# A change to a kernel

A Trainium2 kernel in raw Bass. Each change is traced through the code before it is run; then its result is given, and at the end why.

## The inputs

From the reference program:

~~~python
D_MODEL = 1024
BATCH = 1
SEQ = 512
DEPTH = 2
GRID_W = 64
CTX_LEN = 256
D_FF = 4 * D_MODEL
N_MOD = 6
MLA_HEADS = 8
QK_NOPE = 64
QK_ROPE = 32
QK_DIM = QK_NOPE + QK_ROPE
V_DIM = 64
MLA_WIDTH = MLA_HEADS * V_DIM
Q_LORA = 256
KV_LORA = 128
AXIS_DIM = QK_ROPE // 2
ROPE_THETA = 10000.0
Q_BLOCK = 128
SM_SCALE = 1.0 / math.sqrt(QK_DIM)
CONF_WIDTH = 256
CONF_K = 31
SC_WIDTH = 256
SC_K = 3
MIX_WIDTH = MLA_WIDTH + CONF_WIDTH + SC_WIDTH
Q_END = Q_LORA
KV_START = Q_END
KV_END = KV_START + KV_LORA
ROPE_END = KV_END + QK_ROPE
CONF_END = ROPE_END + 2 * CONF_WIDTH
IN_WIDTH = CONF_END + 3 * SC_WIDTH
EPS = 1e-6
DN_HEADS = 4
DN_DK = 128
DN_DV = 128
DN_CONV = 4
DN_CHUNK = 64
DN_WIDTH = DN_HEADS * DN_DV
POOL_WINDOWS = (2, 4, 8, 16)
POOL_GROUP = 128
POOL_WIDTH = POOL_GROUP * len(POOL_WINDOWS)
SA_HEADS = 4
SA_HEAD_DIM = 128
SA_WIDTH = SA_HEADS * SA_HEAD_DIM
IDX_HEADS = 4
IDX_DIM = 64
TOPK_MAX = 256
NORM_EPS = 1e-6
N_BRANCH = 3
BRANCH_WIDTH = 512
def setup_inputs(seed=0):
    out = dict(first_inputs(seed))
    for name, value in second_inputs(seed + 1).items():
        if name != "x":
            out[name + "_2"] = value
    return out
def setup_inputs(seed=0):
    import zlib
    import numpy as np
    out = dict(_drawn_inputs(seed))
    spreads = {}
    factors = {'g_q': 7.514,
     'conf_dw_b': 5.848,
     'conf_ln_g': 3.876,
     'conf_ln_b': 8.0,
     'norm_g_2': 3.262,
     'gate_b_2': 8.0,
     'dn_onorm_2': 8.0,
     'q_norm_2': 8.0,
     'k_norm_2': 8.0}
    for name, (base, spread) in spreads.items():
        noise = np.random.default_rng([zlib.crc32(name.encode()), seed]).standard_normal(out[name].shape)
        drawn = base * np.exp(spread * noise) if base else spread * noise
        out[name] = jnp.asarray(drawn.astype(out[name].dtype))
    for name, factor in factors.items():
        out[name] = (out[name] * factor).astype(out[name].dtype)
    return out
~~~

## The kernel

This version passes the check below. Parts that the changes do not touch are left out, as marked.

~~~python
import math
from contextlib import ExitStack
from itertools import chain
import numpy as np
import concourse.bass as bass
from concourse import mybir
L = 2
NH, QD = 8, 96
BIG = 1.0e30
SMALL = -3.0e38
MARK = -3.3e38
SM1 = 1.0 / math.sqrt(96.0)
# ... lines 13 to 17 left out
IN2 = {"sm": [(2048, 2056), (5128, 5452)], "qa": [(0, 512)], "ka": [(512, 1024)], "va": [(1024, 1536)],
       "za": [(1536, 2048)], "ub": [(2056, 2568)], "zb": [(2568, 3080)], "qc": [(3080, 3592)],
# ... lines 20 to 136 left out
    def up(self, *events):
        self.n += 1
        for e in events:
            self.at[e] = self.n
        return 1
# ... lines 142 to 149 left out
    def wait_ge(self, sig, event):
        value = event if isinstance(event, int) else sig.at[event]
        if self.met.get(sig, 0) < value:
            self.met[sig] = value
            self.e.wait_ge(sig.h, value)
class Blank:
    def wait_ge(self, *a, **k):
        return self
    def then_inc(self, *a, **k):
        return self
# ... lines 160 to 162 left out
    def wait_ge(self, sig, event):
        return None
# ... lines 165 to 167 left out
def weave(main, side, rate, late=0.0, finish=True):
    due, left = -rate * late, True
    for gap in main:
        due += rate if gap is None else 0.0
        n = gap or 0
        while due >= 1.0:
            due -= 1.0
            n += 1
        while left and n:
            left = next(side, "end") != "end"
            n -= 1
        yield gap
    if finish and left:
        run(side)
def beside(main, side, at):
    for n, gap in enumerate(main, 1):
        for _ in range(at.count(n)):
            next(side, None)
        yield gap
    run(side)
# ... lines 188 to 204 left out
class Ctx:
# ... lines 206 to 310 left out
    def memory(self):
# ... lines 312 to 371 left out
        (self.M, self.SZ, self.WI, self.BE, self.GG, self.GX, self.GC, self.EA, self.SM), a = self.row(
# ... lines 373 to 385 left out
        (self.SZ1, self.YT, self.W1, self.W2), b = self.row(a, [[128, 4, 512], [128, 4, 528], [128, 528], [128, 528]])
# ... lines 387 to 398 left out
        (self.GT0,), d = self.row(b, [[128, 4, 512]])
# ... lines 400 to 427 left out
def pe_program(P, c):
# ... lines 429 to 462 left out
    def product_gemm(stage, mode, parts, T, w, tiles, ready, freed, banks=(0, 1, 2, 3), bs=None):
        aH, aL = parts
        bs = bs or range(T // 128 if mode == "TM" else w // 128)
        for kh, u in enumerate(c.of[stage]):
            c.use(("w", u))
            hi = c.hi(u).rearrange("p (k n) -> p k n", k=2)
            lo = c.lo(u).rearrange("p (k n) -> p k n", k=2)
            P.wait_ge(w_hi, ("cut", u))
            P.wait_ge(w_lo, ("cut", u))
            for k in range(2):
                kk = 2 * kh + k
                at = (kk + first_tile(stage)) % tiles
                for sig, event in ready(at):
                    P.wait_ge(sig, event)
                for b in bs:
                    if kk == 0:
                        opened(banks[b], freed(b))
                        c.where[(stage, b)] = banks[b]
                    for n, (wp, ap) in enumerate(((hi, aH), (hi, aL), (lo, aH))):
                        if mode == "TM":
                            out, lhs, rhs = c.BK[banks[b]][:, 0:w], ap[:, at, 128 * b:128 * b + 128], wp[:, k, :]
                        else:
                            out, lhs, rhs = c.BK[banks[b]][:, 0:T], wp[:, k, 128 * b:128 * b + 128], ap[:, at, 0:T]
                        m = p.matmul(out, lhs, rhs, start=kk == 0 and n == 0, stop=kk == tiles - 1 and n == 2)
                    done = [(stage, b)] if kk == tiles - 1 else []
                    if k == 1 and b == bs[-1]:
                        done += [("w", u)] + ([("end", stage)] if kk == tiles - 1 else [])
                    if done:
                        m.then_inc(gemm.h, gemm.up(*done))
                    if b % 2:
                        yield
# ... lines 494 to 774 left out
    def merged(n):
        nt = 2 if n[0] == "c" else 4
        def ready(k):
            c0 = k // 4 * 4
            return ((act, ("mh", n, c0, nt - 1)), (dve, ("ml", n, c0, nt - 1)))
        return ready
    def project(n):
        nt = 2 if n[0] == "c" else 4
        for h in range(2):
            yield from product_gemm(("wo", n, h), "TM", (c.AH, c.AL), 128 * nt, 512, 8, merged(n),
# ... lines 785 to 814 left out
    def chunk(i, n, D, turn_of):
# ... lines 816 to 820 left out
        P.wait_ge(dve, ("silu", i, "va", 3))
# ... lines 822 to 869 left out
            m.then_inc(product.h, product.up(("e", q, s)))
            B = bank(side, ("tt", q, s - 1), (act, ("TT", q, s - 1)), held=True)
            turn4(B, T, ("tt", q, s - 1))
            yield
            done(("e", q, s), ("tt", q, s - 1))
            B = bank(side, ("f", q, s), (dve, ("T", q, s) if s < 6 else ("TT", q, s)), held=True)
            P.wait_ge(dve, ("X", q, s))
            P.wait_ge(act, ("TT", q, s - 1))
            for h in range(4):
                if s < 6:
                    m = p.matmul(dense(B, h), TT[:, h, :], half(X, h, 0), start=True, stop=True)
                else:
                    m = p.matmul(dense(B, h), X[:, h, :], half(TT, h, 1), start=True, stop=True)
            m.then_inc(product.h, product.up(("f", q, s)))
            yield
            done(("f", q, s))
        B = bank(side, ("h1", q), (act, ("u", q)), held=True)
        P.wait_ge(dve, ("TT", q, 6))
        P.wait_ge(dve, ("vb", q))
        mm4(B, TT, vb, ("h1", q))
        B = bank(side, ("h2", q), (act, ("w", q)), held=True)
        P.wait_ge(pool, ("ke", q))
        mm4(B, Lm, TT, ("h2", q))
        yield
        done(("h1", q), ("h2", q))
        while turn_of[0] < n:
            yield
        B = bank(side, ("h3", q), (dve, ("vn", q)), held=True)
        P.wait_ge(act, ("w", q))
        P.wait_ge(dve, ("S", i, n - 1))
        mm4(B, X, c.ST, ("h3", q))
        yield
        done(("h3", q))
        B = bank(side, ("h4", q), (dve, ("on", q)), held=True)
        P.wait_ge(dve, ("qg", q))
        P.wait_ge(dve, ("vn", q))
        P.wait_ge(dve, ("A", q))
        for h in range(4):
            o = B[:, 128 * h:128 * h + 128]
            p.matmul(o, qT[:, h, :], c.ST[:, h, :], start=True, stop=False)
            m = p.matmul(o, AT[:, h, :], T[:, h, :], start=False, stop=True)
        m.then_inc(product.h, product.up(("h4", q)))
        C = bank(side, ("h5", q), (dve, ("S", i, n)), held=True)
        P.wait_ge(pool, ("kd", q))
        mm4(C, LT, T, ("h5", q))
# ... lines 915 to 920 stand in the diff
        yield
        done(("h6", q))
    def delta(i):
        yield from lanes(lambda n, D, turn_of: chunk(i, n, D, turn_of), c)
    def gates(i, n, h):
        yield from product_gemm(("gate", i, n, h), "FM", (c.AH, c.AL), 512, 512, 8, prepared(f"d{i}"),
                                lambda b: ((act, ("gate", i, n, h, b)),))
    def branch(i, n, h, parts):
        yield from product_gemm(("br", i, n, h), "FM", parts, 512, 512, 4,
                                lambda k: ((dve, ("brh", i, n, k)), (pool, ("brl", i, n, k))),
                                lambda b: ((dve, ("mrl", i, 4 * h + b) if n == 2 else ("brx", i, n, h, b)),),
                                banks=(4, 5, 6, 7) if n == 2 and h else (0, 1, 2, 3))
    def pool_part(i):
        ready = prepared(f"d{i}")
        A2 = (c.AH, c.AL)
        ring = [0, 1, 2, 3]
        yield from product_gemm(("ub", i), "FM", A2, 512, 512, 8, ready, lambda b: ((act, ("ub", i, b)),))
        yield from product_gemm(("zb", i), "FM", A2, 512, 512, 8, ready, lambda b: ((dve, ("zb", i, b)),))
        u, = c.of[("pw", i)]
        c.use(("w", u))
        P.wait_ge(c.s_of(u), ("raw", u))
        for b in range(4):
            B = bank(ring, ("pw", i, b), (dve, ("pw", i, b)))
            P.wait_ge(dve, ("pooled", i, b))
            p.matmul(B, c.raw(u)[:, 128 * b:128 * b + 128], c.YT[:, b, 16:528], start=True, stop=True).then_inc(
                product.h, product.up(("pw", i, b), *([("used", u)] if b == 3 else [])))
        for h in range(2):
            yield from gates(i, 1, h)
            yield from branch(i, 1, h, (c.YB_H, c.YB_L))
        for key in ("kc", "qc"):
            yield from product_gemm((key, i), "TM", A2, 512, 512, 8, ready, lambda b: ((act, ("tm", i, key, b)),))
    def delta_in(i):
        def stream(key):
            return product_gemm((key, i), "FM", (c.AH, c.AL), 512, 512, 8, prepared(f"d{i}"), lambda b: (
                (dve, ("za", i, b) if key == "za" else ("c4", i, key, b)),),
                banks=(4, 5, 6, 7) if key in ("qa", "va") else (0, 1, 2, 3))
        yield from stream("qa")
        ka = stream("ka")
        for _ in range(10):
            next(ka)
            yield
        index_in(i)
        yield from ka
        yield from stream("va")
        side[:] = [4, 5, 6, 7]
# ... lines 966 to 1041 left out
    def gate_part(i):
        for h in range(2):
            yield from gates(i, 0, h)
            yield from branch(i, 0, h, (c.YA_H, c.YA_L))
        yield from gates(i, 2, 0)
# ... lines 1047 to 1049 left out
    def layer(i, first):
# ... lines 1051 to 1065 left out
        yield from gates(i, 2, 1)
# ... lines 1067 to 1137 left out
def act_program(A, c):
# ... lines 1139 to 1155 left out
    def product_gemm(stage, nb, tiles, take, bs=None):
        for kh, u in enumerate(c.of[stage]):
            cut(u, {("cf", "c0"): (1, 1, 2, 2), ("zt", "c1"): (2, 2, 1, 0)}.get(stage, (AHEAD,) * 4)[kh])
            for k in range(2):
                for b in bs or range(nb):
                    if 2 * kh + k == tiles - 1:
                        take(b)
                    if b % 2:
                        yield
# ... lines 1165 to 1482 left out
    def chunk(i, n, D, turn_of):
# ... lines 1484 to 1493 left out
        yield
        A.wait_ge(product, ("d3", q))
        a.activation(T, h4(c.bank(("d3", q))), ACT.Copy).then_inc(act.h, act.up(("gr", q)))
        A.wait_ge(dve, ("gc", i))
        a.activation(s[:, 16:20], c.GC[:, n, :], ACT.Exp).then_inc(act.h, act.up(("eg", q)))
        A.wait_ge(pool, ("dg", q))
        a.activation(s[:, 20:24], s[:, 20:24], ACT.Exp).then_inc(act.h, act.up(("dg", q)))
        A.wait_ge(act, ("gr", q))
        a.activation(s[:, 24:28], T[:, :, 127], ACT.Exp).then_inc(act.h, act.up(("gl", q)))
        yield
        A.wait_ge(turned, ("d5", q))
        a.activation(kT, h4(c.bank(("d5", q))), ACT.Copy).then_inc(act.h, act.up(("kT", q)))
        A.wait_ge(turned, ("d6", q))
        a.activation(qT, h4(c.bank(("d6", q))), ACT.Copy).then_inc(act.h, act.up(("qT", q)))
        A.wait_ge(dve, ("lx", q))
        a.activation(X, X, ACT.Exp).then_inc(act.h, act.up(("lx", q)))
        yield
        A.wait_ge(dve, ("ax", q))
        a.activation(X, X, ACT.Exp).then_inc(act.h, act.up(("ax", q)))
        yield
        A.wait_ge(turned, ("d9", q))
        a.activation(LT, h4(c.bank(("d9", q))), ACT.Copy).then_inc(act.h, act.up(("LT", q)))
        A.wait_ge(dve, ("A", q))
        a.activation(X, T, ACT.Exp).then_inc(act.h, act.up(("qx", q)))
        yield
        for s in range(6):
            w = 1 << s
            def changed(ap):
                return ap.rearrange("p h (g t b) -> p h g t b", t=2, b=w)[:, :, :, 1, :] if s else ap
            yield
            A.wait_ge(turned, ("tt", q, s))
            a.activation(changed(TT), changed(h4(c.bank(("tt", q, s)))), ACT.Copy).then_inc(
                act.h, act.up(("TT", q, s)))
            yield
        yield
        A.wait_ge(product, ("h1", q))
        a.activation(T, h4(c.bank(("h1", q))), ACT.Copy).then_inc(act.h, act.up(("u", q)))
        A.wait_ge(product, ("h2", q))
        a.activation(X, h4(c.bank(("h2", q))), ACT.Copy).then_inc(act.h, act.up(("w", q)))
        while turn_of[0] < n:
            yield
        yield
        yield
        turn_of[0] = n + 1
        A.wait_ge(product, ("h4", q))
# ... lines 1539 to 1544 stand in the diff
        a.activation(c.EA[:, :], c.r2("a_log_2", i), ACT.Exp).then_inc(act.h, act.up(("ea", i)))
        A.wait_ge(dve, ("ga", i))
        a.activation(c.GX[:, :, :], c.GX[:, :, :], ACT.Exp).then_inc(act.h, act.up(("gexp", i)))
        A.wait_ge(act, ("gexp", i))
        a.activation(c.GX[:, :, :], c.GX[:, :, :], ACT.Ln, bias=1.0).then_inc(act.h, act.up(("gln", i)))
    def delta(i):
        yield from lanes(lambda n, D, turn_of: chunk(i, n, D, turn_of), c)
    def gates(i, n, h):
        GT = {0: c.GT0, 1: c.GT1, 2: (c.GT2a, c.GT2b)[h]}[n]
        def gate(b):
            if n == 0 and h == 0:
                A.wait_ge(dve, ("rot", i, "qc", 3))
            if n == 1 and h == 0:
# ... lines 1558 to 1563 stand in the diff
                         bias=c.hgb[:, i, at:at + 1]).then_inc(act.h, act.up(("gate", i, n, h, b)))
        yield from product_gemm(("gate", i, n, h), 4, 8, gate)
    def branch(i, n, h):
        def merged(b):
            if n == 2:
                A.wait_ge(gemm, ("end", ("gate", i, 2, 1)))
                A.wait_ge(dve, ("m", i, n, 4 * h + b))
                a.activation(c.AH[:, 4 * h + b, :], c.bank((("br", i, n, h), b)), ACT.Copy).then_inc(
                    act.h, act.up(("mrh", i, 4 * h + b)))
        yield from product_gemm(("br", i, n, h), 4, 4, merged)
    def half_silu(key, i, dst):
        def take(b):
            if key == "zc":
                A.wait_ge(dve, ("brh", i, 0, b))
                A.wait_ge(pool, ("brl", i, 0, b))
            A.wait_ge(gemm, ((key, i), b))
            a.activation(dst[:, b, :], c.bank(((key, i), b)), ACT.Tanh, scale=0.5).then_inc(
                act.h, act.up((key, i, b)))
        return take
    def pool_part(i):
        def ub(b):
            A.wait_ge(gemm, (("ub", i), b))
            a.activation(c.YT[:, b, 16:528], c.bank((("ub", i), b)), ACT.Copy).then_inc(act.h, act.up(("ub", i, b)))
        yield from product_gemm(("ub", i), 4, 8, ub)
        yield from product_gemm(("zb", i), 4, 8, half_silu("zb", i, c.SZ1))
        for h in range(2):
            yield from gates(i, 1, h)
            yield from branch(i, 1, h)
        yield from product_gemm(("kc", i), 4, 8, lambda b: tm(i, "kc", c.TMS[0], b))
        yield from weave(product_gemm(("qc", i), 4, 8, lambda b: tm(i, "qc", c.TMS[1], b)),
                         normed(i, "kc", c.TMS[0]), 1.0)
    def delta_in(i):
        def tap(key, b):
            n = ("qa", "ka", "va").index(key)
            w = c.c2("conv_w_2", i)[:, 16 * n + 4 * b + 3:16 * n + 4 * b + 4]
            A.wait_ge(dve, ("half", "conv_w_2", i))
            A.wait_ge(gemm, ((key, i), b))
            a.activation(c.F[n][:, b, :], c.bank(((key, i), b)), ACT.Copy, scale=w).then_inc(
                act.h, act.up(("u4", i, key, b)))
        def index():
            for n in range(3):
                A.wait_ge(turned, ("ix", i, n))
                a.activation(c.IQ[:, n, :] if n < 2 else c.IK[:, :], c.bank(("ix", i, n)), ACT.Copy).then_inc(
                    act.h, act.up(("ix", i, n)))
        def scores():
# ... lines 1609 to 1614 left out
        def convs(key):
            f = c.F[("qa", "ka", "va").index(key)]
            for b in range(4):
                yield
                A.wait_ge(dve, ("c4", i, key, b))
                if b >= 2:
                    A.wait_ge(dve, ("silu", i, key, b - 2))
                elif key != "qa":
                    A.wait_ge(dve, ("silu", i, "qa" if key == "ka" else "ka", b + 2))
# ... lines 1624 to 1640 left out
    def tm(i, key, TM, b):
        A.wait_ge(dve, ("brx", i, 1, 1, 3))
# ... lines 1643 to 1683 left out
    def gate_part(i):
        for h in range(2):
            yield from gates(i, 0, h)
            yield from branch(i, 0, h)
        yield from gates(i, 2, 0)
    def layer(i, first):
# ... lines 1690 to 1702 left out
        yield from gates(i, 2, 1)
# ... lines 1704 to 1760 left out
def dve_program(V, c):
# ... lines 1762 to 1764 left out
    def product_gemm(stage, nb, tiles, take, bs=None):
        for kh in range(len(c.of[stage])):
            for k in range(2):
                for b in bs or range(nb):
                    if 2 * kh + k == tiles - 1:
                        take(b)
                    if b % 2:
                        yield
# ... lines 1773 to 2197 left out
    def chunk(i, n, D, turn_of):
# ... lines 2199 to 2237 left out
        V.wait_ge(dve, ("qg", q))
        v.tensor_tensor(X, Lm, mask(lev[:, 0, :]), ALU.mult).then_inc(dve.h, dve.up(("l0", q)))
        V.wait_ge(dve, ("l0", q))
        v.tensor_tensor(T, mask(ident), X, ALU.subtract).then_inc(dve.h, dve.up(("T", q, 0)))
        yield
        for l in range(1, 7):
            w = 1 << l
            def parts4(ap, odd):
                return ap.rearrange("p h (g t b) -> p h g t b", t=2, b=w)[:, :, :, odd, :]
            def dense(o):
                return o[:, 0:256].rearrange("p (h g b) -> p h g b", h=4, b=w)
            yield
            msk = lev[:, l, :].rearrange("p (g t b) -> p g t b", t=2, b=w)[:, :, 0, :]
            V.wait_ge(product, ("e", q, l))
            if l == 6:
                V.wait_ge(pool, ("X0", q))
            v.tensor_tensor(parts4(X, 0), dense(c.bank(("e", q, l))),
                            msk.unsqueeze(1).to_broadcast([128, 4, 64 // w, w]), ALU.mult).then_inc(
                dve.h, dve.up(("X", q, l)))
            yield
            V.wait_ge(product, ("f", q, l))
            if l < 6:
                V.wait_ge(turned, ("tt", q, l - 1))
                v.tensor_tensor(parts4(T, 0), parts4(T, 0), dense(c.bank(("f", q, l))), ALU.subtract).then_inc(
                    dve.h, dve.up(("T", q, l)))
            else:
                v.tensor_tensor(parts4(TT, 1), parts4(TT, 1), dense(c.bank(("f", q, l))), ALU.subtract).then_inc(
                    dve.h, dve.up(("TT", q, l)))
        yield
        while turn_of[0] < n:
            yield
        yield
        V.wait_ge(product, ("h3", q))
        V.wait_ge(act, ("u", q))
        v.tensor_tensor(T, T, h4(c.bank(("h3", q))), ALU.subtract).then_inc(dve.h, dve.up(("vn", q)))
        yield
        V.wait_ge(act, ("gl", q))
        V.wait_ge(product, ("h4", q))
        v.tensor_tensor(St, St, bc(s[:, 24:28]), ALU.mult).then_inc(dve.h, dve.up(("sg", q)))
        V.wait_ge(product, ("h5", q))
        V.wait_ge(dve, ("sg", q))
        v.tensor_tensor(St, St, h4(c.bank(("h5", q))), ALU.add).then_inc(dve.h, dve.up(("S", i, n)))
        turn_of[0] = n + 1
        V.wait_ge(act, ("on", q))
        v.tensor_reduce(s[:, 28:32], X, AX.X, ALU.add).then_inc(dve.h, dve.up(("os", q)))
# ... lines 2283 to 2288 stand in the diff
        v.scalar_tensor_tensor(c.SZ[:, :, cs], h4(c.bank(("h6", q))), c.c2("dn_onorm_2", i)[:, 0:1], c.SZ[:, :, cs],
                               ALU.mult, ALU.mult).then_inc(dve.h, dve.up(("dn", q)))
        yield
    def decays(i):
        be, gg, gx = (x[:, :, :] for x in (c.BE, c.GG, c.GX))
        V.wait_ge(act, ("be", i))
        v.tensor_scalar(be, be, 0.5, 0.5, ALU.mult, ALU.add).then_inc(dve.h, dve.up(("be", i)))
        v.tensor_tensor(gg, c.SM[:, :, 4:8], c.r2("dt_bias_2", i).unsqueeze(1).to_broadcast([128, 4, 4]),
                        ALU.add).then_inc(dve.h, dve.up())
        V.wait_ge(dve, dve.n)
        v.tensor_scalar(gx, gg, -1.0, None, ALU.mult).then_inc(dve.h, dve.up())
        V.wait_ge(dve, dve.n)
        v.tensor_tensor(gx, gx, gg, ALU.min).then_inc(dve.h, dve.up(("ga", i)))
        V.wait_ge(act, ("gln", i))
        v.scalar_tensor_tensor(gg, gg, 0.0, gx, ALU.max, ALU.add).then_inc(dve.h, dve.up())
        V.wait_ge(dve, dve.n)
        v.tensor_tensor(gg, gg, c.EA[:, :].unsqueeze(1).to_broadcast([128, 4, 4]), ALU.mult).then_inc(
            dve.h, dve.up())
        V.wait_ge(dve, dve.n)
        v.tensor_scalar(gg, gg, -1.0, None, ALU.mult).then_inc(dve.h, dve.up(("gg", i)))
    def delta(i):
        v.memset(c.ST[:, :, :], 0.0).then_inc(dve.h, dve.up(("S", i, -1)))
        yield from lanes(lambda n, D, turn_of: chunk(i, n, D, turn_of), c)
    def gates(i, n, h):
        yield from product_gemm(("gate", i, n, h), 4, 8, lambda b: None)
    def branch(i, n, h):
        GT = {0: c.GT0, 1: c.GT1, 2: (c.GT2a, c.GT2b)[h]}[n]
        def take(b):
            def low(b):
                kk = 4 * h + b
                V.wait_ge(act, ("mrh", i, kk))
                v.tensor_tensor(c.AL[:, kk, :], c.bank((("br", i, n, h), b)), c.AH[:, kk, :].bitcast(F32),
                                ALU.subtract).then_inc(dve.h, dve.up(("mrl", i, kk)))
            m, B = c.M[:, 4 * h + b, :], c.bank((("br", i, n, h), b))
            V.wait_ge(gemm, (("br", i, n, h), b))
            V.wait_ge(act, ("gate", i, n, h, b))
            if n == 1:
                v.scalar_tensor_tensor(m, GT[:, b, :], 1.0, B, ALU.add, ALU.mult).then_inc(
                    dve.h, dve.up(("brx", i, n, h, b), ("m", i, n, 4 * h + b)))
# ... lines 2328 to 2338 stand in the diff
                V.wait_ge(dve, ("brx", i, n, h, b))
                v.tensor_tensor(B, B, m, ALU.add).then_inc(dve.h, dve.up(("m", i, n, 4 * h + b)))
                if b:
                    low(b - 1)
                if b == 3:
                    low(3)
        yield from product_gemm(("br", i, n, h), 4, 4, take)
    def silu(key, i, dst):
        def take(b):
            V.wait_ge(act, (key, i, b))
            v.scalar_tensor_tensor(dst[:, b, :], dst[:, b, :], 1.0, c.bank(((key, i), b)), ALU.add,
                                   ALU.mult).then_inc(dve.h, dve.up((key, i, b)))
        return take
    def to_branch(i, n, src, dst):
        for k in range(4):
            v.tensor_copy(dst[:, k, :], src[:, k, :]).then_inc(dve.h, dve.up(("brh", i, n, k)))
            yield
    def pool_part(i):
        def windows():
            P = c.con("pc").rearrange("p (g n) -> p g n", g=4)
            V.wait_ge(pool, ("pad", i))
            for b in range(4):
                U = c.YT[:, b, :]
                src, w = U, 1
                V.wait_ge(act, ("ub", i, b))
                for m in range(b + 1):
                    dst = (c.W1, c.W2)[m % 2]
                    V.wait_ge(dve, dve.n)
                    v.tensor_tensor(dst[:, 2 * w - 1:528], src[:, 2 * w - 1:528], src[:, w - 1:528 - w],
                                    ALU.add).then_inc(dve.h, dve.up())
                    src, w = dst, 2 * w
                    if m % 2:
                        yield
                V.wait_ge(dve, dve.n)
                v.scalar_tensor_tensor(U[:, 32:528], src[:, 32:528], 1.0 / w, U[:, 32:528], ALU.mult,
                                       ALU.subtract).then_inc(dve.h, dve.up())
                v.tensor_tensor(src[:, 16:32], src[:, 16:32], P[:, b, :], ALU.mult).then_inc(dve.h, dve.up())
                V.wait_ge(dve, dve.n)
                v.tensor_tensor(U[:, 16:32], src[:, 16:32], U[:, 16:32], ALU.subtract).then_inc(
# ... lines 2378 to 2384 stand in the diff
            v.scalar_tensor_tensor(c.SZ1[:, b, :], c.bank(("pw", i, b)), c.c2("pool_scale_2", i)[:, b:b + 1],
                                   c.SZ1[:, b, :], ALU.mult, ALU.mult).then_inc(dve.h, dve.up(("pw", i, b)))
        V.wait_ge(dve, ("pw", i, 3))
        yield from weave(gates(i, 1, 0), to_branch(i, 1, c.SZ1, c.YB_H), 0.5)
        yield from branch(i, 1, 0)
        yield from gates(i, 1, 1)
        yield from branch(i, 1, 1)
        yield from product_gemm(("kc", i), 4, 8, lambda b: None)
        yield from weave(product_gemm(("qc", i), 4, 8, lambda b: None), normed(i, "kc", c.TMS[0]), 1.0)
    def delta_in(i):
        cw = c.c2("conv_w_2", i).rearrange("p (c k) -> p c k", c=12)
        def convs(key):
            n = ("qa", "ka", "va").index(key)
            def silu(b):
                f = c.F[n][:, b, :]
                V.wait_ge(act, ("tq", i, key, b))
                v.scalar_tensor_tensor(f, c.TQ[b % 2][:, :], 1.0, f, ALU.add, ALU.mult).then_inc(
                    dve.h, dve.up(("silu", i, key, b)))
            for b in range(4):
                f, w, B = c.F[n][:, b, :], cw[:, 4 * n + b, :], c.bank(((key, i), b))
                V.wait_ge(dve, ("half", "conv_w_2", i))
                V.wait_ge(act, ("u4", i, key, b))
                for k in range(1, 4):
                    v.scalar_tensor_tensor(f[:, k:512], B[:, 0:512 - k], w[:, 3 - k:4 - k], f[:, k:512], ALU.mult,
                                           ALU.add).then_inc(dve.h, dve.up(("c4", i, key, b)))
                    V.wait_ge(dve, dve.n)
                yield
                if b:
                    silu(b - 1)
                if b == 3:
                    silu(3)
                yield
        def index():
            ric, ris = (c.con(w).rearrange("p (t n) -> p t n", t=4) for w in ("ric", "ris"))
            V.wait_ge(act, ("sm", i, 3))
            for t in range(4):
                w = c.SM[:, t, 8:328].rearrange("p (h n) -> p h n", h=5)
                rotate(w[:, :, 0:32], w[:, :, 32:64], w[:, :, 0:32], w[:, :, 32:64],
                       ric[:, t, :].unsqueeze(1).to_broadcast([128, 5, 32]),
                       ris[:, t, :].unsqueeze(1).to_broadcast([128, 5, 32]), [x[:, :, 0:32] for x in c.RT5],
                       ("irx", i, t), ("ir", i, t))
                yield
            v.tensor_scalar(c.WI[:, :, :], c.SM[:, :, 328:332], 1.0 / 16, None, ALU.mult).then_inc(
                dve.h, dve.up(("wi", i)))
        def scores():
# ... lines 2430 to 2453 left out
        za = weave(product_gemm(("za", i), 4, 8, silu("za", i, c.SZ)), convs("va"), 1.0)
# ... lines 2455 to 2490 left out
    def sparse_in(i):
# ... lines 2492 to 2495 left out
        yield from weave(product_gemm(("zc", i), 4, 8, silu("zc", i, c.SZ)), work, 0.72)
# ... lines 2497 to 2499 left out
            SC, cs = c.SEL[t][:, :], slice(128 * t, 128 * t + 128)
            V.wait_ge(dve, ("acc", i, t, 3))
            v.tensor_tensor(c.SEL[t][:, cs], c.SEL[t][:, cs], c.con("tri"), ALU.min).then_inc(dve.h, dve.up(("tri", i, t)))
            V.wait_ge(dve, ("tri", i, t))
            for n in range(16):
                if n:
                    V.wait_ge(dve, ("chosen", i, t))
                v.max(out=m8, in_=SC).then_inc(dve.h, dve.up())
                V.wait_ge(dve, dve.n)
                v.match_replace(out=SC, in_to_replace=m8, in_values=SC, imm_value=MARK).then_inc(
                    dve.h, dve.up(("chosen", i, t)))
                yield
            V.wait_ge(dve, ("chosen", i, t))
            v.tensor_scalar(SC, SC, -3.2e38, -BIG, ALU.is_gt, ALU.mult).then_inc(dve.h, dve.up(("bias", i, t)))
    def attend(i, t):
        nk, cs, bias = 128 * (t + 1), slice(128 * t, 128 * t + 128), c.SEL[t] if t else c.con("cb")
        for hp in range(2):
            q = (i, t, hp)
            mx, nm, rs, ri = (c.st2[:, 16 + 2 * j:18 + 2 * j] for j in range(4))
            for j in range(2):
                V.wait_ge(product, ("sl", q, j))
                if t:
                    V.wait_ge(dve, ("bias", i, t))
                if hp or t:
                    V.wait_ge(turned, ("sp", (i, t, 0) if hp else (i, t - 1, 1), 1))
                v.tensor_tensor(c.P2[:, j, 0:nk], c.bank(("sl", q, j))[:, 0:nk], bias[:, 0:nk], ALU.add).then_inc(
                    dve.h, dve.up(("sl", q, j)))
            V.wait_ge(dve, ("sl", q, 1))
            v.tensor_reduce(mx, c.P2[:, :, 0:nk], AX.X, ALU.max).then_inc(dve.h, dve.up(("mx", q)))
            V.wait_ge(dve, ("mx", q))
            v.tensor_scalar(nm, mx, -SM2, None, ALU.mult).then_inc(dve.h, dve.up(("nm", q)))
            yield
            yield
            V.wait_ge(act, ("sx", q, 1))
            v.reciprocal(ri, rs).then_inc(dve.h, dve.up(("ri", q)))
            yield
            V.wait_ge(product, ("so", q))
            V.wait_ge(dve, ("ri", q))
            if t:
                V.wait_ge(turned, ("sy", i, t - 1))
            v.tensor_tensor(c.O[:, 256 * hp:256 * hp + 256].rearrange("p (h n) -> p h n", h=2),
                            c.bank(("so", q))[:, 0:256].rearrange("p (h n) -> p h n", h=2),
                            ri.unsqueeze(2).to_broadcast([128, 2, 128]), ALU.mult).then_inc(dve.h, dve.up(("so", q)))
            yield
        V.wait_ge(turned, ("sy", i, t))
# ... lines 2545 to 2555 stand in the diff
            xs = c.X[:, b, 512 * h:512 * h + 512]
            V.wait_ge(gemm, (("wout", i, s), b))
            v.scalar_tensor_tensor(xs, c.bank((("wout", i, s), b)), 0.5, xs, ALU.mult, ALU.add).then_inc(
                dve.h, dve.up(("x", f"d{i}", h, b)))
        second = prep_pair(f"d{i}", 1)
        main = beside(weave(product_gemm(("sm", i, 0), 4, 8, lambda b: None, (0, 1)), first, 1.0), only(second, 3),
                      ((6, 7, 7), (5, 6, 7))[i])
        yield from beside(main, stream, (1, 2)) if i == 0 else main
        onward(second, 2)
        yield from weave(product_gemm(("sm", i, 1), 4, 8, lambda b: None, (2, 3)), second, 1.0)
        yield from delta_in(i)
        yield from weave(weave(pool_part(i), delta(i), 0.48), choose(i), 0.5)
        yield from sparse_in(i)
        yield from weave(gate_part(i), sparse(attend, i), 0.57)
        for t in range(4):
            V.wait_ge(dve, ("sy", i, t))
        run(to_branch(i, 2, c.SZ, c.YC_H))
        yield from gates(i, 2, 1)
        for h in range(2):
            yield from branch(i, 2, h)
        for h in range(3):
            last = product_gemm(("wout", i, h), 4, 8, lambda b: out(h, b), tokens(h))
            yield from beside(last, only(ahead[0], 5), AT_PAIR) if (i, h) == (0, 2) else last
    v.memset(c.PS[:, :], 0.0).then_inc(dve.h, dve.up("cleared"))
    V.wait_ge(loaded, 48)
    for i in range(L):
        w = c.c1("conf_dw_w", i)
        v.tensor_scalar(w, w, 0.5, None, ALU.mult).then_inc(dve.h, dve.up(("half", "conf_dw_w", i)))
    V.wait_ge(act, "th")
    v.tensor_scalar(c.TH[:, :, :], c.TH[:, :, :], 0.5, 0.5, ALU.mult, ALU.add).then_inc(dve.h, dve.up("th"))
    V.wait_ge(dve, "th")
    v.tensor_tensor(c.SCV[:, :, :], c.SCV[:, :, :], c.TH[:, :, :], ALU.mult).then_inc(dve.h, dve.up("scv"))
    g = onward(prep("c0"), 3)
    run(mods(0, 0, 1))
    onward(g, 1)
    run(mods(0, 1, 2))
    onward(g, 1)
    steps = beside(beside(mix("c0"), g, (1, 2, 3, 9, 11, 13, 15)), mods(0, 4, 5), (48,))
    for n in (2, 3):
        onward(steps, 4)
        run(mods(0, n, n + 1))
    run(steps)
    rest = onward(weave(heads("c0"), mods(0, 5, 12), 0.45, -1.0), 2 * NH + 2)
    next(rest)
# ... lines 2600 to 2635 left out
def pool_program(G, c):
# ... lines 2637 to 2651 left out
    def product_gemm(stage, nb, tiles, take, bs=None):
        for kh, u in enumerate(c.of[stage]):
            cut(u, {("cf", "c0"): (1, 1, 2, 2), ("zt", "c1"): (2, 2, 1, 0)}.get(stage, (AHEAD,) * 4)[kh])
            for k in range(2):
                for b in bs or range(nb):
                    if 2 * kh + k == tiles - 1:
                        take(b)
                    if b % 2:
                        yield
# ... lines 2661 to 2826 left out
            yield from weave(down(gr), chain((0,), ahead), rate) if gr == 3 and rate else down(gr)
    def bc(col):
        return col.unsqueeze(2).to_broadcast([128, 4, 128])
    def chunk(i, n, D, turn_of):
        kn, T, Lm, LT, AT, TT, X = (D[j][:, :, :] for j in range(7))
        s, q = D[7], (i, n)
        G.wait_ge(dve, ("ks", q))
        rstd(s[:, 4:8], s[:, 0:4], 1.0, ("kr", q))
        G.wait_ge(dve, ("qs", q))
        rstd(s[:, 12:16], s[:, 8:12], 1.0, ("qr0", q))
        G.wait_ge(pool, ("qr0", q))
        g.tensor_scalar(s[:, 12:16], s[:, 12:16], SM2, None, ALU.mult).then_inc(pool.h, pool.up(("qr", q)))
        yield
        G.wait_ge(act, ("eg", q))
        G.wait_ge(dve, ("be", i))
        g.tensor_tensor(s[:, 16:20], s[:, 16:20], c.BE[:, n, :], ALU.mult).then_inc(pool.h, pool.up(("bg", q)))
        G.wait_ge(act, ("gr", q))
        G.wait_ge(dve, ("gc", i))
        g.tensor_tensor(s[:, 20:24], T[:, :, 127], c.GC[:, n, :], ALU.subtract).then_inc(pool.h, pool.up(("dg", q)))
        yield
        yield
        yield
        G.wait_ge(act, ("LT", q))
        G.wait_ge(dve, ("l0", q))
        G.wait_ge(pool, ("bg", q))
        g.tensor_tensor(Lm, kn, bc(s[:, 16:20]), ALU.mult).then_inc(pool.h, pool.up(("ke", q)))
        yield
        for l in range(1, 7):
            if l == 6:
                G.wait_ge(product, ("f", q, l - 1))
                g.memset(X.rearrange("p h (t b) -> p h t b", t=2)[:, :, 1, :], 0.0).then_inc(
                    pool.h, pool.up(("X0", q)))
            yield
            if l == 6:
                G.wait_ge(product, ("e", q, l))
                G.wait_ge(act, ("dg", q))
                g.tensor_tensor(LT, kn, bc(s[:, 20:24]), ALU.mult).then_inc(pool.h, pool.up(("kd", q)))
            yield
        yield
        while turn_of[0] < n:
            yield
        yield
        yield
        turn_of[0] = n + 1
        G.wait_ge(dve, ("os", q))
# ... lines 2872 to 2877 stand in the diff
        yield from product_gemm(("br", i, n, h), 4, 4, lambda b: None)
    def to_branch(i, n, src, hi, lo):
        for k in range(4):
            G.wait_ge(dve, ("brh", i, n, k))
            g.tensor_tensor(lo[:, k, :], src[:, k, :], hi[:, k, :].bitcast(F32), ALU.subtract).then_inc(
                pool.h, pool.up(("brl", i, n, k)))
            yield
    def pool_part(i):
        g.memset(c.YT[:, :, 0:16], 0.0).then_inc(pool.h, pool.up(("pad", i)))
        yield from product_gemm(("ub", i), 4, 8, lambda b: None)
        yield from product_gemm(("zb", i), 4, 8, lambda b: None)
        yield from weave(gates(i, 1, 0), to_branch(i, 1, c.SZ1, c.YB_H, c.YB_L), 0.5)
        yield from branch(i, 1, 0)
        yield from gates(i, 1, 1)
        yield from branch(i, 1, 1)
        yield from product_gemm(("kc", i), 4, 8, lambda b: None)
        yield from weave(product_gemm(("qc", i), 4, 8, lambda b: None), normed(i, "kc"), 1.0)
    def delta_in(i):
        def index():
            ric, ris = (c.con(w).rearrange("p (t n) -> p t n", t=4) for w in ("ric", "ris"))
            G.wait_ge(act, ("sm", i, 3))
            for t in range(4):
                w = c.SM[:, t, 8:328].rearrange("p (h n) -> p h n", h=5)
                if t:
                    G.wait_ge(dve, ("ir", i, t - 1))
                rotate(w[:, :, 0:32], w[:, :, 32:64], ric[:, t, :].unsqueeze(1).to_broadcast([128, 5, 32]),
                       ris[:, t, :].unsqueeze(1).to_broadcast([128, 5, 32]), [x[:, :, 0:32] for x in c.RT5],
                       ("irx", i, t))
                yield
        yield from weave(product_gemm(("qa", i), 4, 8, lambda b: None), index(), 0.3)
        for key in ("ka", "va", "za"):
            yield from product_gemm((key, i), 4, 8, lambda b: None)
    def normed(i, key):
        for b in range(4):
            G.wait_ge(dve, ("nm", i, key, b))
            root(c.st[:, 16 + 4 * b:20 + 4 * b], ("nr", i, key, b))
            yield
            yield
            yield
    def sparse_in(i):
        work = chain(to_branch(i, 0, c.SZ, c.YA_H, c.YA_L), normed(i, "qc"))
        yield from weave(product_gemm(("vc", i), 4, 8, lambda b: None), work, 0.72, finish=False)
        yield from weave(product_gemm(("zc", i), 4, 8, lambda b: None), work, 0.72)
    def attend(i, t):
        for _ in range(9):
            yield
    def gate_part(i):
        for h in range(2):
            yield from gates(i, 0, h)
            yield from branch(i, 0, h)
        yield from gates(i, 2, 0)
    def layer(i, first, stream=iter(())):
# ... lines 2930 to 2940 left out
        yield from gates(i, 2, 1)
# ... lines 2942 to 3116 left out
~~~

## The check

Each version is built for the chip and then run in the instruction-level simulator with its race detector on. The run must end, and the outputs must be finite and agree with the reference within bounds. A version can fail by a data race, a semaphore race, a deadlock, NaN or inf, wrong values, a read of memory that it has not written, or a refusal by the build. The simulator fills memory that was never written with NaN and refuses most reads of bytes that still belong to an earlier tile.

## Change 1, to the kernel above

~~~diff
--- before.py
+++ after.py
@@ -915,6 +915,8 @@
         yield
         done(("h4", q), ("h5", q))
         turn_of[0] = n + 1
+        if n == 3:
+            yield
         B = bank(side, ("h6", q), (dve, ("dn", q)), held=True)
         P.wait_ge(dve, ("on", q))
         turn4(B, X, ("h6", q))
@@ -1539,6 +1541,8 @@
         a.activation(X, h4(c.bank(("h4", q))), ACT.Square).then_inc(act.h, act.up(("on", q)))
         yield
         yield
+        if n == 3:
+            yield
     def decays(i):
         A.wait_ge(act, ("sm", i, 3))
         a.activation(c.BE[:, :, :], c.SM[:, :, 0:4], ACT.Tanh, scale=0.5).then_inc(act.h, act.up(("be", i)))
@@ -1558,6 +1562,8 @@
                 A.wait_ge(dve, ("pooled", i, 3))
             if n < 2 and h == 1:
                 A.wait_ge(dve, ("m", i, n, b))
+            if n == 2 and h == 0:
+                A.wait_ge(dve, ("m", i, 0, 7))
             A.wait_ge(gemm, (("gate", i, n, h), b))
             at = 8 * n + 4 * h + b
             a.activation(GT[:, b, :], c.bank((("gate", i, n, h), b)), ACT.Tanh, scale=0.5,
@@ -2283,6 +2289,8 @@
         V.wait_ge(pool, ("or", q))
         v.tensor_tensor(X, h4(c.bank(("h4", q))), bc(s[:, 32:36]), ALU.mult).then_inc(dve.h, dve.up(("on", q)))
         yield
+        if n == 3:
+            yield
         V.wait_ge(turned, ("h6", q))
         for b in range(4):
             V.wait_ge(dve, ("za", i, b))
@@ -2328,11 +2336,6 @@
             elif n == 0:
                 v.scalar_tensor_tensor(GT[:, b, :], GT[:, b, :], 1.0, B, ALU.add, ALU.mult).then_inc(
                     dve.h, dve.up(("brx", i, n, h, b)))
-                if b == 3:
-                    V.wait_ge(dve, ("brx", i, n, h, b))
-                    for k in range(4):
-                        m = c.M[:, 4 * h + k, :]
-                        v.tensor_tensor(m, m, GT[:, k, :], ALU.add).then_inc(dve.h, dve.up(("m", i, n, 4 * h + k)))
             else:
                 v.scalar_tensor_tensor(B, GT[:, b, :], 1.0, B, ALU.add, ALU.mult).then_inc(
                     dve.h, dve.up(("brx", i, n, h, b)))
@@ -2378,7 +2381,8 @@
                     dve.h, dve.up(("pooled", i, b)))
                 yield
         yield from product_gemm(("ub", i), 4, 8, lambda b: None)
-        yield from weave(product_gemm(("zb", i), 4, 8, silu("zb", i, c.SZ1)), windows(), 0.7)
+        yield from beside(product_gemm(("zb", i), 4, 8, silu("zb", i, c.SZ1)), windows(),
+                          (2, 4, 6, 6, 8, 10, 12, 12))
         for b in range(4):
             V.wait_ge(product, ("pw", i, b))
             V.wait_ge(dve, ("zb", i, b))
@@ -2545,11 +2549,17 @@
         v.scalar_tensor_tensor(c.SZ[:, :, cs], h4(c.bank(("sy", i, t))), 0.5, c.SZ[:, :, cs], ALU.mult,
                                ALU.mult).then_inc(dve.h, dve.up(("sy", i, t)))
         yield
+    def merged(i, h):
+        for k in range(4):
+            m = c.M[:, 4 * h + k, :]
+            V.wait_ge(dve, ("brx", i, 0, h, k))
+            v.tensor_tensor(m, m, c.GT0[:, k, :], ALU.add).then_inc(dve.h, dve.up(("m", i, 0, 4 * h + k)))
+            yield
     def gate_part(i):
+        yield from gates(i, 0, 0)
         for h in range(2):
-            yield from gates(i, 0, h)
             yield from branch(i, 0, h)
-        yield from gates(i, 2, 0)
+            yield from beside(gates(i, 0, 1) if h == 0 else gates(i, 2, 0), merged(i, h), (3, 6, 9, 12))
     def layer(i, first, stream=iter(())):
         def out(s, b):
             h = min(s, 1)
@@ -2872,6 +2882,8 @@
         rstd(s[:, 32:36], s[:, 28:32], 1.0 / 128, ("or", q))
         yield
         yield
+        if n == 3:
+            yield
     def gates(i, n, h):
         yield from product_gemm(("gate", i, n, h), 4, 8, lambda b: None)
     def branch(i, n, h):
~~~

### Trace

1. Inventory, in the diff's order.
 - PE `chunk`: for n == 3, one more `yield` after `turn_of[0] = n + 1`, before the `h6` bank is taken from `side`.
 - ACT `chunk`: for n == 3, one more trailing `yield`.
 - ACT `gates`: for n == 2, h == 0, a new wait on dve `("m", i, 0, 7)`.
 - DVE `chunk`: for n == 3, one more `yield` between the `on` product and the wait for `h6`.
 - DVE `branch`, n == 0: the adds of GT0 into M after b == 3 are removed.
 - DVE `pool_part`: `windows()` is placed by `beside(..., (2, 4, 6, 6, 8, 10, 12, 12))` instead of `weave(..., 0.7)`.
 - DVE: new generator `merged(i, h)` performs the removed adds; `gate_part` spreads it beside the next gate GEMM at (3, 6, 9, 12).
 - Pool `chunk`: for n == 3, one more trailing `yield`.

2. The four extra yields. Do the engines still step the last chunk alike? Each of PE, ACT, DVE and Pool gains exactly one for n == 3, so equal counts stay equal. PE previously took `h6` one step after `h5`; it now does so two steps after. DVE waits for `turned ("h6", q)` one step later as well, so the distance from PE's issue to DVE's wait is unchanged. PE's wait on dve `("on", q)` only moves later in PE's queue, which gives `h4` -> ACT `on` -> DVE `os` -> Pool `or` -> DVE `on` more room. None of those depends on anything PE issues after `h6`.

3. Banks in that gap. `done(("h4", q), ("h5", q))` runs before the new yield, so another user of `side` could take a bank first. A bank from `side` passes through `bank(side, ..., held=True)` with a named freeing event, and the printed GEMMs beside it in `pool_part` use banks 0 to 3, with `ring = [0, 1, 2, 3]` for `pw`. `delta_in` sets `side[:] = [4, 5, 6, 7]`. Chunk 3 is the last chunk, and it keeps one bank for `h6`. The bodies of `bank` and `lanes` are left out; the printed calls show no new overlap. X, which `turn4` reads, gains no printed writer within the gap.

4. Delayed tail on DVE. `dn` for chunk 3 writes `c.SZ[:, :, cs]` one step later. The readers, `to_branch(i, 0, ...)`, belong to `sparse_in`, which `layer` starts after the whole woven `pool_part`/`delta` generator. `weave` runs an unfinished side to its end with `run(side)`. So an additional step cannot leave `dn` behind its reader.

5. `windows`. Count its yields: b = 0 gives 1, b = 1 gives 2, b = 2 gives 2, b = 3 gives 3 (m = 1, m = 3, end), 8 in all. The tuple holds 8 entries, and `at.count(n)` is 2 at 6 and at 12. Trip 2 emits all of b = 0; trip 4 reaches m = 1 of b = 1; trip 6 finishes b = 1 and reaches m = 1 of b = 2; trip 8 finishes b = 2; trip 10 reaches m = 1 of b = 3; trip 12 reaches m = 3 and then `("pooled", i, 3)`. The GEMM yields 16 times, and its `silu` takes come after yield 14, so all pooling work precedes them, as at 0.7 per yield (8 steps by trip 12).

6. Do the waits inside `windows` survive? Each add begins with `V.wait_ge(dve, dve.n)`, taken on resumption, so it also covers any delta instruction in between. `("ub", i, b)` comes from the stage ACT runs before zb. PE's `("pw", i, b)` matmuls wait for `("pooled", i, b)` and come after the zb GEMM in PE order. `beside` passes on the main stream's gaps and swallows the side's, as `weave` does, so the outer rates 0.48 and 0.5 count the same steps.

7. Removed block. Its only wait was dve `("brx", i, 0, h, 3)`. In its place `merged` has `V.wait_ge(dve, ("brx", i, 0, h, k))` before reading `c.GT0[:, k, :]`. The Trainium skill warns that consecutive Vector instructions without a semaphore can read stale data; this wait covers the read after write. M[4h + k] was written by branch 1 with a far lower dve count, so the same wait covers it. Both operands are SBUF tiles of [128, 512], as in the removed instruction.

8. GT0 reuse for h == 1. Can ACT's tanh overwrite a slice before it is added? `if n < 2 and h == 1: A.wait_ge(dve, ("m", i, n, b))` names exactly the add that reads GT0[:, b]. `merged(i, 0)` emits m 0, 1, 2, 3 at yields 3, 6, 9, 12 of gate (0, 1). DVE's `branch(i, 0, 1)`, which rewrites GT0, follows in the same queue and also waits for `act ("gate", i, 0, 1, b)`. Ordered.

9. Deadlock at h == 1? ACT's take(0) lies after its yield 14, while DVE queues m(0, 3) at yield 12. What DVE has queued before it is attend steps up to an earlier point of the stream. Attend has 9 steps per t on DVE and on Pool, 36 in all, and `gate_part` has 16 + 8 + 16 + 8 + 16 = 64 gaps; 64 * 0.57 = 36.5. At gap 36 DVE has taken about 20 attend steps. ACT's weaving lines are left out; with a like rate it has queued those steps before its wait. For the banks of gate (0, 1) PE needs only `brx` events, and these are still incremented in `branch` before `merged`.

10. The new wait for gate (2, 0). m(0, 4) to m(0, 7) are queued at gaps 51, 54, 57, 60. ACT's first take is after gap 62. Before m(0, 7), DVE has at most about 33 attend steps (59 * 0.57 = 33.6); ACT at gap 62 has about 35. m(0, 7) needs `brx(0, 1, 3)`, hence `gate(0, 1, 3)` and the GEMM `br(0, 1)`, all queued earlier on ACT and PE. PE's gate (2, 0) matmuls wait at kk == 0 for banks freed by `("brx", i, 0, 1, b)`, not for m. No cycle closes.

11. Later overwriting of GT0. ACT's writes to GT2a and, later in its queue, GT2b stand after the wait for m(0, 7), so any aliasing with GT0 that these lines could have is ordered. The memory map is partly left out.

12. Readers of M. Branch 2 does `v.tensor_tensor(B, B, m, ALU.add)` after `V.wait_ge(dve, ("brx", i, 2, h, b))`, a count beyond all m(0, *) increments. `beside` ends with `run(side)`, so all four adds precede the end of `gate_part`. The event names ("m", i, 0, 4h + k) are complete for 0 to 7, each incremented once per layer.

13. The name `merged` is new in the printed part of `dve_program`; whether a left-out line there uses it cannot be seen. ACT's `merged(b)` and PE's `merged(n)` are in other scopes.

14. Weighing. The riskiest new access is the late read of GT0 by m(0, 4..7) beside ACT's next gate; `A.wait_ge(dve, ("m", i, 0, 7))` closes it, and the queue positions 60 against 62 leave that wait satisfiable. No fault was found; left-out aliasing and weaving are the remaining doubt. The forecast is that the version passes.

Verdict before the run: it passes the check (chance of passing: 84 in 100).

### Result

The version passed the check. It also gave the right result on a Trainium2 chip.

## Why change 1 passed

A near version failed with a data race:

~~~text
RaceCondition: Single-core race (core 0)
WRITE(t182_230) without proper synchronization with prior op READ(t181_229) which is DVE instruction #1839, but this WRITE is only synchronized with DVE instructions through #1838.
Prior Instruction I-24217 : DVE TensorTensor out=[dt.float32@t119_167_set+3584:[[4096, 128], [1, 512]]] in=[dt.float32@t119_167_set+3584:[[4096, 128], [1, 512]], dt.float32@t181_229_set+1536:[[2048, 128], [1, 512]]] op=AluOpType.add  update:S[s_dve]++1
[cut]
~~~

From that version to this one:

~~~diff
--- before.py
+++ after.py
@@ -1563,4 +1563,6 @@
             if n < 2 and h == 1:
                 A.wait_ge(dve, ("m", i, n, b))
+            if n == 2 and h == 0:
+                A.wait_ge(dve, ("m", i, 0, 7))
             A.wait_ge(gemm, (("gate", i, n, h), b))
             at = 8 * n + 4 * h + b
~~~

The delicate place is the last added row, `m(i, 0, 7)`, which `merged(i, 1)` now queues at yield 12 of gate (2, 0). It still reads `c.GT0[:, 3, :]` while ACT approaches the tanh writes of `gates(i, 2, 0)` into `c.GT2a`.

The near version lacked only `A.wait_ge(dve, ("m", i, 0, 7))`. Its message names the read. The output starts at +3584 = 7 × 512, which fits `c.M[:, 7, :]`. The second operand starts at +1536 = 3 × 512 in a tile of row 2048, which fits `c.GT0[:, 3, :]`. The writer, t182_230, is another name whose bytes overlap t181_229. It is likely `GT2a`, written by ACT; the message names neither, and the memory map is partly left out.

The write was ordered behind DVE only through #1838, one short of the read, #1839. The rule comes from the message: a write must be synchronised with the earlier read of those bytes. The added wait stands ahead of the tanh in ACT's queue, so it orders the write behind all of `m(i, 0, 4)` to `m(i, 0, 7)`.

The wait can be met: the add is queued at gap 60 and ACT's first take comes after gap 62.

The trace in hindsight. Steps 10, 11 and 14 decided it: they name the late GT0 read, the wait on `("m", i, 0, 7)`, and queue positions 60 against 62, which recount as 48 + 12 and 48 + 14. The near version's message confirms the overlap that step 11 could only allow for, though not the name of the second tile.

Steps 3, 9 and 13 leaned on left-out lines: the bodies of `bank` and `lanes`, ACT's weaving, and other uses of the name `merged`. The pass settles these for the simulator: no race, no deadlock and no build refusal arose. The chip result is a separate run that also came out right. The near version on a chip is not run.

To carry over. When the last reads of a buffer are moved to a later point in one engine's queue, check that each later write to those bytes, under any tile name that may share them, is synchronised with the last moved read, as here by a wait, and check that this read is queued where such a wait can still be met.
